# A change to a kernel

A Trainium2 kernel in Tile. Each change is traced through the code before it is run; then its result is given, and at the end why.

## The inputs

From the reference program:

~~~python
D_MODEL = 1024
BATCH = 1
SEQ = 1024
DEPTH = 1
MIX_WIDTH = D_MODEL
ATTN_WIDTH = MIX_WIDTH // 2
POOL_WIDTH = MIX_WIDTH - ATTN_WIDTH
HEAD_DIM = 64
N_HEADS = ATTN_WIDTH // HEAD_DIM
POOL_WINDOWS = (2, 4, 8, 16)
N_POOL_GROUPS = len(POOL_WINDOWS)
POOL_GROUP = POOL_WIDTH // N_POOL_GROUPS
D_FF = 4 * D_MODEL
PLE_DIM = 256
Q_BLOCK = 128
LN_EPS = 1e-5
RMS_EPS = 1e-6
DN_ALPHA = float((2 * DEPTH) ** 0.25)
DN_BETA = float((8 * DEPTH) ** -0.25)
PROJ_WIDTH = 3 * ATTN_WIDTH + POOL_WIDTH
kernel_name = "hymba_stickbreak_pool_deepnorm"
_first_inputs = setup_inputs
_narrow_inputs = setup_inputs
~~~

The reference program's inputs, by name, type and shape:

~~~text
x: float32 [1, 1024, 1024]
p: float32 [1, 1, 1024, 256]
emb_ln_g: float32 [1024]
emb_ln_b: float32 [1024]
w_in: float32 [1, 1024, 2048]
attn_out_g: float32 [1, 512]
w_pool: float32 [1, 4, 128, 128]
pool_scale: float32 [1, 512]
w_out: float32 [1, 1024, 1024]
ln1_g: float32 [1, 1024]
ln1_b: float32 [1, 1024]
w_up: float32 [1, 1024, 4096]
w_down: float32 [1, 4096, 1024]
ln2_g: float32 [1, 1024]
ln2_b: float32 [1, 1024]
w_ple: float32 [1, 256, 1024]
w_ple_gate: float32 [1, 1024, 1024]
ln3_g: float32 [1, 1024]
ln3_b: float32 [1, 1024]
~~~

## The kernel

This version passes the check below. Parts that the changes do not touch are left out, as marked.

~~~python
from contextlib import ExitStack
import concourse.bass as bass
import concourse.tile as tile
from concourse import mybir
from concourse.masks import make_identity
from concourse._compat import with_exitstack
F32 = mybir.dt.float32
F32R = mybir.dt.float32r
AF = mybir.ActivationFunctionType
ALU = mybir.AluOpType
AX = mybir.AxisListType
PSUM = bass.MemoryType.PSUM
DRAM = bass.MemoryType.DRAM
P = 128
S = 1024
D = 1024
NT = S // P
NK = D // P
CH = 512
NH = 8
HD = 64
FF = 4096
NF = FF // P
WINDOWS = (2, 4, 8, 16)
PAD = 16
ALPHA = float(2 ** 0.25)
LN_EPS = 1e-5
RMS_EPS = 1e-6
@with_exitstack
def hymba_layer(ctx: ExitStack, tc: tile.TileContext, x, p, emb_g, emb_b, w_in, attn_g, w_pool,
# ... lines 31 to 33 left out
    V, A, G, T = nc.vector, nc.scalar, nc.gpsimd, nc.tensor
    x, out, p = x[0], out[0], p[0, 0]
    w_in, w_pool, w_out, w_up, w_down = w_in[0], w_pool[0], w_out[0], w_up[0], w_down[0]
    w_ple, w_gate = w_ple[0], w_gate[0]
    const = ctx.enter_context(tc.tile_pool(name="const", bufs=1))
    small = ctx.enter_context(tc.tile_pool(name="small", bufs=4))
    sb = ctx.enter_context(tc.tile_pool(name="sb", bufs=1))
    pspool = ctx.enter_context(tc.tile_pool(name="ps", bufs=1, space=PSUM))
    dram = ctx.enter_context(tc.tile_pool(name="dram", bufs=1, space=DRAM))
    BUFS = {"X": 8, "K": 14, "ra": 6, "at": 4, "VS": 3, "DG": 1, "wr": 2, "wt": 4}
    def slot(tag, name, dt=F32):
        return sb.tile([P, 1024], dt, name=name, tag=tag, bufs=BUFS[tag])
    def big(name):
        return sb.tile([P, 2048], F32R, name=name, tag="X", bufs=BUFS["X"])
    def bank(tag, name="bk"):
        return pspool.tile([P, CH], F32, name=name, tag=tag, bufs=2)
    def split(src, h, l, eng=None):
        A.copy(out=h, in_=src)
        (eng or V).tensor_tensor(out=l, in0=src, in1=h.bitcast(F32), op=ALU.subtract)
    def mm3(ps, lh, ll, rh, rl, start, stop, **kw):
        T.matmul(ps, lhsT=lh, rhs=rh, start=start, stop=False, **kw)
        T.matmul(ps, lhsT=lh, rhs=rl, start=False, stop=False, **kw)
        T.matmul(ps, lhsT=ll, rhs=rh, start=False, stop=stop, **kw)
    def load(dst, src):
        nc.sync.dma_start(out=dst, in_=src)
    def load_split(src, h, l, shape=None, eng=None):
        raw = slot("wr", "wraw")
        load(raw.rearrange(*shape[:1], **shape[1]) if shape else raw, src)
        split(raw, h, l, eng)
    def load_rows(tag, vec, name):
        t = slot(tag, name)
        load(t, vec.unsqueeze(0).broadcast_to([P, D]))
        return t
    def col_block(w, c0):
        h, l = slot("wt", "wh", F32R), slot("wt", "wl", F32R)
        sh = ("p (k c) -> p k c", dict(c=P))
        load_split(w[:, c0:c0 + P].rearrange("(k p) c -> p k c", p=P), h, l, sh)
        return h.rearrange(sh[0], **sh[1]), l.rearrange(sh[0], **sh[1])
    def norm_stats(src, tag="", st=None):
        if st is None:
            st = small.tile([P, 2, 6], F32, name="st", tag="st" + tag)
            for n in range(2):
                V.bn_stats(out=st[:, n, :], in_=src[:, n * CH:(n + 1) * CH])
        mv = small.tile([P, 2], F32, name="mv", tag="mv" + tag)
        V.bn_aggr(out=mv, in_=st)
        var = small.tile([P, 1], F32, name="var", tag="var" + tag)
        V.tensor_scalar_add(out=var, in0=mv[:, 1:2], scalar1=LN_EPS)
        rs = small.tile([P, 1], F32, name="rs", tag="rs" + tag)
        G.tensor_tensor(out=rs, in0=var, in1=mhalf[:, 0:1], op=ALU.pow)
        return mv, rs
    def norm_apply(src, dst, g, b, stats, done=None):
        mv, rs = stats
        parts = [slice(0, CH), slice(CH, D)] if done else [slice(0, D)]
        for cs in parts:
            V.scalar_tensor_tensor(out=dst[:, cs], in0=src[:, cs], scalar=mv[:, 0:1],
                                   in1=g[:, cs], op0=ALU.subtract, op1=ALU.mult)
        for cs in parts:
            V.scalar_tensor_tensor(out=dst[:, cs], in0=dst[:, cs], scalar=rs, in1=b[:, cs],
                                   op0=ALU.mult, op1=ALU.add)
            if done:
                done(cs)
    def layer_norm(src, dst, g, b, tag="", st=None, done=None):
        norm_apply(src, dst, g, b, norm_stats(src, tag, st), done)
    def transposed(src, tags, k0, n):
        tp = bank(tags, "tp")
        for j in range(n):
            T.transpose(tp[:, j * P:(j + 1) * P], src[:, (k0 + j) * P:(k0 + j + 1) * P], ident)
        return tp[:, 0:n * P].rearrange("p (k t) -> p k t", t=P)
    ident = const.tile([P, P], F32, name="ident")
    make_identity(nc, ident)
    mhalf = const.tile([P, 16], F32, name="mhalf")
    V.memset(mhalf, -0.5)
    rc = const.tile([P, 16], F32, name="rc")
    for i in range(16):
        V.memset(rc[:, i:i + 1], 1.0 / (i + 1))
    hm = const.tile([P, 2], F32, name="hm")
    V.memset(hm, 0.0)
    V.memset(hm[0:HD, 0:1], 1.0 / HD)
    V.memset(hm[HD:P, 1:2], 1.0 / HD)
    eps = const.tile([P, 1], F32, name="eps")
    V.memset(eps, RMS_EPS)
    osc = const.tile([P, NK], F32, name="osc")
    xspill = dram.tile([NT, P, D], F32, name="xspill")
    xh = [[big("xh").rearrange("p (k t) -> p k t", t=CH) for _ in range(2)] for _ in range(2)]
    xl = [[big("xl").rearrange("p (k t) -> p k t", t=CH) for _ in range(2)] for _ in range(2)]
    def x_ap(parts, k, c):
        return parts[c][k // 4][:, k % 4, :]
    wv, xt, xn = [], {}, {}
# ... lines 122 to 124 left out
    vspill = dram.tile([NT, P, D], F32, name="vspill")
    mspill = dram.tile([NK, P, S], F32, name="mspill")
    def fetch0(i):
        xt[i] = slot("K", "xt")
        load(xt[i], x[i * P:(i + 1) * P, :])
    def fetch_wv(kk):
        load_split(w_in[kk * 256:(kk + 1) * 256, 1024:1536]
                   .rearrange("(k p) c -> p k c", p=P), *wv[kk],
                   ("p (k c) -> p k c", dict(c=CH)), G if kk else V)
    def norm0(i):
        xn[i] = slot("K", "xn")
        layer_norm(xt[i], xn[i], g0, b0)
        ts = slice(i % 4 * P, (i % 4 + 1) * P)
        for q in range(2):
            tp = transposed(xn[i], "b4", 4 * q, 4)
            split(tp, xh[i // 4][q][:, :, ts], xl[i // 4][q][:, :, ts])
    def values(i):
        ts = slice(i % 4 * P, (i % 4 + 1) * P)
        pv = bank("b0", "pv")
        for k in range(NK):
            wh, wl = wv[k // 2]
            cs = slice(k % 2 * CH, (k % 2 + 1) * CH)
            mm3(pv, x_ap(xh, k, i // 4)[:, ts], x_ap(xl, k, i // 4)[:, ts], wh[:, cs], wl[:, cs],
                k == 0, k == NK - 1)
        vst = slot("ra", "vst", F32R)
        parts = vst.rearrange("p (h w d) -> p h w d", w=2, d=HD)
        split(pv.rearrange("p (h d) -> p h d", d=HD), parts[:, :, 0, :], parts[:, :, 1, :])
        load(vspill[i], vst.bitcast(F32))
    class Stream:
        def __init__(self):
            self.parts, self.names, self.due, self.rate = [], [], 0.0, 0.0
        def add(self, steps, name=None):
            self.parts.append(steps)
            self.names.append(name)
        def run(self, n):
            while n > 0 and self.parts:
                if next(self.parts[0], None) is None:
                    self.parts.pop(0)
                    self.names.pop(0)
                else:
                    n -= 1
        def share(self, amount):
            self.due += amount * self.rate
            self.run(int(self.due))
            self.due -= int(self.due)
        def until(self, name):
            while name in self.names:
                self.run(1)
        def finish(self):
            self.run(1 << 30)
    fill = Stream()
    rows = [slice(0, HD), slice(HD, P)]
    blocks = []
    for pr in range(4):
        blocks += [pr * P, 512 + pr * P]
    blocks += [1536 + g * P for g in (3, 2, 1, 0)]
    loaded = {}
    def fetch(c0):
        if c0 not in loaded:
            loaded[c0] = col_block(w_in, c0)
    def proj_chunk(c0, c, evacuate):
        fetch(c0)
        wh, wl = loaded[c0]
        pq = bank("b0", "pq")
        for k in range(NK):
            mm3(pq, wh[:, k, :], wl[:, k, :], x_ap(xh, k, c), x_ap(xl, k, c),
                k == 0, k == NK - 1)
            if k == 1 and blocks.index(c0) + 1 < len(blocks):
                fetch(blocks[blocks.index(c0) + 1])
            if k == NK - 1:
                evacuate(slice(c * CH, (c + 1) * CH), pq)
            yield True
    def queries_keys(pr):
        t = {}
        def q_out(cs, pq):
            if "qs" not in t:
                t["qs"] = [slot("K", "qs", F32R) for _ in range(2)]
            for j in range(2):
                r, r2, qs = rows[j], rows[1 - j], t["qs"][j]
                A.copy(out=qs[r, cs], in_=pq[r])
                V.tensor_tensor(out=qs[r2, cs], in0=pq[r], in1=qs.bitcast(F32)[r, cs],
                                op=ALU.subtract)
        def k_out(cs, pq):
            if "kl" not in t:
                t["kl"] = [slot("K", "kl", F32R) for _ in range(2)]
                t["kh"] = [slot("K", "kh", F32R) for _ in range(2)]
                for j in range(2):
                    G.memset(t["kl"][j].bitcast(F32)[rows[1 - j], :], 0.0)
            for j in range(2):
                r, kh = rows[j], t["kh"][j]
                hf = kh.bitcast(F32)
                A.copy(out=kh[r, cs], in_=pq[r])
                V.tensor_tensor(out=t["kl"][j][r, cs], in0=pq[r], in1=hf[r, cs], op=ALU.subtract)
                nc.sync.dma_start(out=hf[rows[1 - j], cs], in_=hf[r, cs])
        for c in range(2):
            fill.add(proj_chunk(pr * P, c, q_out))
            fill.add(proj_chunk(512 + pr * P, c, k_out), (pr, c))
        return t
    def head_parts(t, j):
        return t["qs"][j], t["kh"][j], t["kl"][j]
    pspill = dram.tile([NT, P, D], F32, name="pspill")
    def embed_start(half):
        praw = slot("VS", "praw").rearrange("p (i e) -> p i e", e=256)
        load(praw, p[half * CH:(half + 1) * CH, :].rearrange("(i q) e -> q i e", q=P))
        if half == 0:
            for k in range(2):
                pw.append((slot("K", "pwh", F32R), slot("K", "pwl", F32R)))
                load_split(w_ple[k * P:(k + 1) * P, :], *pw[k])
        ph, pl = [slot("K", nm, F32R).rearrange("p (k t) -> p k t", t=CH) for nm in ("ph", "pl")]
        for i in range(4):
            ts = slice(i * P, (i + 1) * P)
            split(transposed(praw[:, i, :], "b6", 0, 2), ph[:, :, ts], pl[:, :, ts])
        pt.append((ph, pl))
    def embed(i):
        ts = slice(i % 4 * P, (i % 4 + 1) * P)
        ph, pl = pt[i // 4]
        pe = slot("wt" if i < 4 else "VS", "pe")
        for c in range(2):
            cs = slice(c * CH, (c + 1) * CH)
            ps = bank("b2", "pe")
            for k in range(2):
                mm3(ps, ph[:, k, ts], pl[:, k, ts], pw[k][0][:, cs], pw[k][1][:, cs],
                    k == 0, k == 1)
            A.copy(out=pe[:, cs], in_=ps)
        embedded[i] = pe
    def leave_embed(i):
        load(pspill[i], embedded[i])
    embedded = {}
    pw, pt = [], []
    heads = {pr: queries_keys(pr) for pr in range(4)}
    def leave0(i):
        load(xspill[i], xn[i])
    with tc.manual_schedule(engines={mybir.EngineType.SP}):
        embed_start(0)
        fetch0(0)
        g0 = load_rows("K", emb_g, "g0")
        b0 = load_rows("K", emb_b, "b0")
        fetch_wv(0)
        fetch_wv(1)
# ... lines 264 to 269 left out
    embed(1)
    load(osc[:, 0:4], attn_g[0].rearrange("(k p) -> p k", p=P))
    load(osc[:, 4:8], pool_scale[0].rearrange("(k p) -> p k", p=P))
    for i in range(NT):
        if i and i + 2 < NT:
            fetch0(i + 2)
        if i + 1 < NT:
            norm0(i + 1)
        if i == 2:
            embed_start(1)
        if i + 2 < NT:
            embed(i + 2)
        values(i)
# ... lines 283 to 286 left out
        if i:
            leave0(i)
            if i + 1 < NT:
                leave_embed(i + 1)
        if i in (4, 6):
            fill.run(8)
    fill.until((0, 0))
    diag = slot("DG", "diag")
    V.memset(diag, 0.0)
    V.tensor_copy(out=diag[:, S - P:S], in_=ident)
    oraw = {}
    RATES = (0.37, 0.6)
    AHEAD = 3
    def head_values(pr, j):
        vs, h = slot("VS", "vs", F32R), 2 * pr + j
        load(vs.bitcast(F32).rearrange("p (t d) -> p t d", d=P),
             vspill[:, :, h * P:(h + 1) * P].rearrange("t p d -> p t d"))
        return vs.rearrange("p (t d) -> p t d", d=P)
    class Tile:
        def __init__(self, pr, j, t):
            self.pr, self.j, self.t, self.n = pr, j, t, (t + 1) * P
    def weigh(k):
        if k.t == 0:
            k.vs = head_values(k.pr, k.j)
        else:
            k.vs = tiles[tiles.index(k) - 1].vs
        t, n = k.t, k.n
        qs, kh, kl = head_parts(heads[k.pr], k.j)
        if n <= CH:
            ra = slot("ra", "ra")
            rr, aa = ra[:, 0:CH], ra[:, CH:S]
        else:
            rr, aa = slot("ra", "rr"), slot("ra", "aa")
        for c in range(0, n, CH):
            e = min(n, c + CH)
            z = bank("b2", "z")[:, 0:e - c]
            T.matmul(z, lhsT=qs[:, t * P:(t + 1) * P], rhs=kh[:, c:e], start=True, stop=False)
            T.matmul(z, lhsT=qs[:, t * P:(t + 1) * P], rhs=kl[:, c:e], start=False, stop=True)
            A.activation(out=rr[:, c:e], in_=z, func=AF.Sigmoid, scale=-0.125)
            A.activation(out=aa[:, c:e], in_=z, func=AF.Sigmoid, scale=0.125)
        V.tensor_tensor_scan(out=rr[:, 0:n][:, ::-1], data0=rr[:, 0:n][:, ::-1],
                             data1=diag[:, S - n:S][:, ::-1], initial=0.0,
                             op0=ALU.mult, op1=ALU.add)
        G.tensor_tensor(out=aa[:, 0:n - 1], in0=aa[:, 0:n - 1], in1=rr[:, 1:n], op=ALU.mult)
        G.memset(aa[:, n - 1:n], 0.0)
        k.aa = aa
    def turn(k):
        if k.t % 2 == 0:
            k.parts = []
            for c in range(0, k.t + 2, 4):
                k.parts.append([slot("at", nm, F32R).rearrange("p (k t) -> p k t", t=2 * P)
                                for nm in ("ath", "atl")])
        else:
            k.parts = tiles[tiles.index(k) - 1].parts
        us = slice(k.t % 2 * P, (k.t % 2 + 1) * P)
        for c in range(0, k.t + 1, 4):
            m = min(4, k.t + 1 - c)
            tr = transposed(k.aa, "b4", c, m)
            h, l = k.parts[c // 4]
            split(tr, h[:, 0:m, us], l[:, 0:m, us])
    def gather(k):
        o, nb = bank("b6", "o"), k.t + 1
        todo = [(i, 0) for i in range(nb)] + [(i, 1) for i in range(nb)][::-1]
        for n, (i, w) in enumerate(todo):
            s0 = P if i == nb - 1 else 0
            T.matmul(o[:, s0:2 * P], lhsT=k.vs[:, i, :],
                     rhs=k.parts[i // 4][w][:, i % 4, s0:2 * P],
                     start=(n == 0), stop=(n == len(todo) - 1))
        ob = small.tile([HD, 2 * P], F32, name="ob", bufs=2)
        A.copy(out=ob, in_=o[HD:P, 0:2 * P])
        if k.pr not in oraw:
            oraw[k.pr] = slot("K", "oraw")
        V.tensor_tensor(out=oraw[k.pr][rows[k.j], (k.t - 1) * P:(k.t + 1) * P],
                        in0=o[0:HD, 0:2 * P], in1=ob, op=ALU.add)
    def rms_square(pr):
        sq[pr] = slot("ra", "sq")
        A.activation(out=sq[pr], in_=oraw[pr], func=AF.Square)
    def rms_stats(pr):
        pm = bank("b6", "pm")[:, 0:2 * NT]
        for i in range(NT):
            T.matmul(pm[:, 2 * i:2 * i + 2], lhsT=sq[pr][:, i * P:(i + 1) * P], rhs=hm,
                     start=True, stop=True)
        rs = small.tile([P, 2 * NT], F32, name="rms", bufs=2)
        A.activation(out=rs, in_=pm, func=AF.Identity, bias=eps)
        G.tensor_tensor(out=rs, in0=rs, in1=mhalf, op=ALU.pow)
        ms[pr] = slot("K", "ms")
        G.tensor_copy(out=ms[pr].rearrange("p (n d) -> p n d", d=HD),
                      in_=rs.unsqueeze(2).broadcast_to([P, 2 * NT, HD]))
    def rms_apply(pr, c):
        cs = slice(c * CH, (c + 1) * CH)
        pb = bank("b6", "pb")
        for i in range(4):
            T.transpose(pb[:, i * P:(i + 1) * P],
                        ms[pr][:, (4 * c + i) * P:(4 * c + i + 1) * P], ident)
        V.scalar_tensor_tensor(out=oraw[pr][:, cs], in0=oraw[pr][:, cs],
                               scalar=osc[:, pr:pr + 1], in1=pb, op0=ALU.mult, op1=ALU.mult)
        if pr < 3 and c:
            load(mspill[pr], oraw[pr])
    pooled = {}
    def pool_steps(g):
        t = {}
        def u_out(cs, pq):
            if not t:
                t["h"], t["l"] = slot("K", "uh", F32R), slot("K", "ul", F32R)
            split(pq, t["h"][:, cs], t["l"][:, cs])
        return [proj_chunk(1536 + g * P, c, u_out) for c in range(2)] + [pool_group(g, t)]
    def pool_group(g, t):
        uh, ul = t["h"], t["l"]
        w = WINDOWS[g]
        wpr = small.tile([P, P], F32, name="wpr", bufs=1)
        load(wpr, w_pool[g])
        wph = small.tile([P, P], F32R, name="wph", bufs=1)
        wpl = small.tile([P, P], F32R, name="wpl", bufs=1)
        split(wpr, wph, wpl)
        y = slot("K", "y")
        for c in range(2):
            cs = slice(c * CH, (c + 1) * CH)
            pp = bank("b0", "pp")
            mm3(pp, wph, wpl, uh[:, cs], ul[:, cs], True, True)
            A.activation(out=y[:, cs], in_=pp, func=AF.Identity, scale=osc[:, 4 + g:5 + g])
            yield True
        s, n = y, 1
        while n < w:
            s2 = slot("K", "s2")
            G.tensor_tensor(out=s2[:, n:], in0=s[:, n:], in1=s[:, 0:S - n], op=ALU.add)
            A.copy(out=s2[:, 0:n], in_=s[:, 0:n])
            s, n = s2, 2 * n
        d = pooled[g] = slot("K", "pooled")
        V.scalar_tensor_tensor(out=d, in0=s, scalar=1.0 / w, in1=y, op0=ALU.mult,
                               op1=ALU.subtract)
        e = small.tile([P, 16], F32, name="e", bufs=2)
        V.tensor_tensor(out=e[:, 0:w - 1], in0=s[:, 0:w - 1], in1=rc[:, 0:w - 1], op=ALU.mult)
        V.tensor_tensor(out=d[:, 0:w - 1], in0=e[:, 0:w - 1], in1=y[:, 0:w - 1],
                        op=ALU.subtract)
        if g:
            load(mspill[4 + g], d)
    sq, ms = {}, {}
    tiles = [Tile(pr, j, t) for pr in range(4) for j in range(2) for t in range(NT)]
    groups = [pool_steps(g) for g in (3, 2, 1, 0)]
    for g in range(4):
        fill.add(groups[g][0])
        if g:
            fill.add(groups[g - 1][2])
        fill.add(groups[g][1])
    fill.add(groups[3][2])
    later = {}
    with tc.manual_schedule(engines={mybir.EngineType.PE}):
        for n in range(-AHEAD, len(tiles)):
            if n >= 0:
                k = tiles[n]
                turn(k)
            if n + AHEAD < len(tiles):
                ahead = tiles[min(n + AHEAD + 1, len(tiles) - 1)]
                if ahead.j == 0 and ahead.t % 4 == 0:
                    fill.until((ahead.pr, ahead.t // 4))
                weigh(tiles[n + AHEAD])
            fill.rate = RATES[0] if n < 48 else RATES[1]
            if n < 0:
                fill.run(3)
            else:
                fill.share(k.n / P + 1.5)
                if k.t % 2:
                    gather(k)
                for f, *args in later.pop(n, ()):
                    f(*args)
                if k.j == 1 and k.t == NT - 1:
                    rms_square(k.pr)
                    later.setdefault(n + 2, []).append((rms_stats, k.pr))
                    later.setdefault(n + 8, []).append((rms_apply, k.pr, 0))
                    later.setdefault(n + 10, []).append((rms_apply, k.pr, 1))
        fill.run(4)
        rms_stats(3)
        fill.finish()
        rms_apply(3, 0)
        rms_apply(3, 1)
    mixh, mixl = {}, {}
    NG = NF // 2
    korder = (7, 6, 5, 4, 0, 1, 2, 3)
    def mix(k):
        both = big("mix")
        mixh[k], mixl[k] = both[:, 0:S], both[:, S:2 * S]
        raw = pooled[0] if k == 4 else oraw[3] if k == 3 else None
        if raw is None:
            raw = slot("K", "mraw")
            load(raw, mspill[k])
        split(raw, mixh[k], mixl[k])
    OPS = {"p1": ("a11", "b11"), "p2": ("a12", "b21"), "p3": ("s4", "b22"), "p4": ("a22", "t4"),
           "p5": ("s1", "t1"), "p6": ("s2", "t2"), "p7": ("s3", "t3")}
    L, R = slice(0, CH), slice(CH, S)
    def tt(eng, o, i0, i1, op=ALU.subtract):
        eng.tensor_tensor(out=o, in0=i0, in1=i1, op=op)
    xb = {}
    def x_pair(name):
        xb[name] = [[slot("K", name + w, F32R).rearrange("p (k t) -> p k t", t=CH)
                     for _ in range(2)] for w in "hl"]
    def x_op(name, k):
        h, l = xb[name]
        if name[0] == "t":
            return h[:, k, :], l[:, k, :]
        return h[k // 2][:, k % 2, :], l[k // 2][:, k % 2, :]
    def x_split(name, tp, ts):
        h, l = xb[name]
        for m in range(2):
            split(tp[:, 2 * m:2 * m + 2, :], h[m][:, :, ts], l[m][:, :, ts])
    xval = {}
    tokens = "p (k t) -> p k t"
    def normed(i, tps):
        t = i % 4
        ts = slice(t * P, (t + 1) * P)
        xval[i] = slot("ra" if i < 6 else "K", "xval")
        if i < 4:
            for cs, name, tp in zip((L, R), ("b11", "b21"), tps):
                A.copy(out=xval[i][:, cs].rearrange(tokens, t=P), in_=tp)
                x_split(name, tp, ts)
            return
        x_sum("t1", t, tps)
        x_sum("t2", t, tps)
        if i > 5:
            x_parts("t2", t)
        x_split("b22", tps[1], ts)
    def x_sum(name, t, tps=None, eng=V):
        b11, b21, t1, t2 = [xval[i][:, cs] for i in (t, t + 4) for cs in (L, R)]
        v = lambda u: u.rearrange(tokens, t=P)
        if name == "t1":
            tt(V, v(t1), tps[0], v(b11))
        elif name == "t2":
            tt(V, v(t2), tps[1], v(t1))
        elif name == "t3":
            tt(eng, b11, t2, b11)
        else:
            tt(eng, b21, b21, t2)
    def x_parts(name, t, eng=V):
        if name not in xb:
            xb[name] = [big(name + w).rearrange(tokens, t=CH) for w in "hl"]
        b11, b21, t1, t2 = [xval[i][:, cs] for i in (t, t + 4) for cs in (L, R)]
        ts = slice(t * P, (t + 1) * P)
        split({"t1": t1, "t2": t2, "t3": b11, "t4": b21}[name].rearrange(tokens, t=P),
              xb[name][0][:, :, ts], xb[name][1][:, :, ts], eng)
    wraw, wop = {}, {}
    def up_load(g, f):
        wraw[g, f] = slot("wr" if f == 0 else "DG", "uraw")
        load(wraw[g, f].rearrange("p (k c) -> p k c", c=P),
             w_up[:, (2 * g + f) * P:(2 * g + f + 1) * P].rearrange("(k p) c -> p k c", p=P))
    def up_high(g, names, val, tag):
        h, l = slot(tag, "uh", F32R), slot(tag, "ul", F32R)
        A.copy(out=h, in_=val)
        for name, cs in zip(names, (L, R)):
            wop[g, name] = h[:, cs], l[:, cs]
        return lambda: tt(V, l, val, h.bitcast(F32))
    lows = {}
    def up_first_high(g, tag="at"):
        lows[g, 0] = up_high(g, ("a11", "a12"), wraw[g, 0], tag)
    def up_s21(g):
        r1, r2 = wraw[g, 0], wraw[g, 1]
        s21 = wraw[g, 2] = slot("VS", "s21")
        tt(V, s21[:, R], r2[:, L], r2[:, R], ALU.add)
        tt(V, s21[:, L], s21[:, R], r1[:, L])
    def up_s21_high(g):
        lows[g, 1] = up_high(g, ("s2", "s1"), wraw[g, 2], "wt")
    def up_s3(g):
        tt(V, wraw[g, 1][:, L], wraw[g, 0][:, L], wraw[g, 1][:, L])
    def up_s3_high(g):
        lows[g, 2] = up_high(g, ("s3", "a22"), wraw[g, 1], "wt")
    def up_s4(g):
        tt(V, wraw[g, 0][:, R], wraw[g, 0][:, R], wraw[g, 2][:, L])
    def up_s4_high(g):
        both = slot("VS", "s4", F32R)
        wop[g, "s4"] = both[:, L], both[:, R]
        val = wraw[g, 0][:, R]
        A.copy(out=both[:, L], in_=val)
        lows[g, 3] = lambda: tt(V, both[:, R], val, both.bitcast(F32)[:, L])
    hspill = dram.tile([NG, P, 7 * CH], F32, name="hspill")
    tspill = dram.tile([NG, P, 4 * CH], F32, name="tspill")
    rspill = dram.tile([NT, P, D], F32, name="rspill")
    dsum = {}
    def down_fetch(g):
        dsum[g] = [slot("K", "draw") for _ in range(2)]
        for f in range(2):
            load(dsum[g][f], w_down[(2 * g + f) * P:(2 * g + f + 1) * P, :])
    def down_sums(g):
        r = dsum[g]
        tt(G, r[0][:, L], r[0][:, R], r[0][:, L])
        tt(G, r[0][:, R], r[1][:, R], r[0][:, R])
        tt(G, r[1][:, R], r[1][:, R], r[0][:, L])
        tt(G, r[1][:, L], r[1][:, L], r[1][:, R])
    def down_out(g):
        for n, (f, cs) in enumerate(((1, R), (0, L), (0, R), (1, L))):
            load(tspill[g, :, n * CH:(n + 1) * CH], dsum[g][f][:, cs])
    hid, ups = {}, {}
    def hidden(g, n):
        if (g, n) not in hid:
            hid[g, n] = slot("ra", "hid%d" % n)
        return hid[g, n]
    def square(o):
        A.activation(out=o, in_=o, func=AF.Square)
    def relu2(o, src=None):
        A.activation(out=o, in_=o if src is None else src, func=AF.Relu)
        square(o)
    def quarter(g, name):
        n, cs = {"a11": (0, L), "a12": (0, R), "s2": (1, L), "s1": (1, R), "s4": (2, L),
                 "s3": (2, R), "a22": (3, L), "a21": (3, R)}[name]
        return hidden(g, n)[:, cs]
    def up(g, name):
        a, b = OPS[name]
        wh, wl = wop[g, a]
# ... lines 592 to 601 left out
    def keep(g, name):
        A.copy(out=quarter(g, name), in_=ups[g, "A"])
    def take(g, name, key):
        o = quarter(g, name)
        tt(V, o, ups[g, key], o, ALU.add)
    def hidden_sums(g, n):
        q = lambda name: quarter(g, name)
        if n == 0:
            tt(V, q("s1"), q("a21"), q("a22"), ALU.add)
            tt(V, q("s2"), q("s1"), q("a11"))
        else:
            tt(V, q("s4"), q("a12"), q("s2"))
            tt(V, q("s3"), q("a11"), q("a21"))
    def hidden_out(g, n):
        load(hspill[g, :, n * S:min(n * S + S, 7 * CH)],
             hidden(g, n)[:, L] if n == 3 else hidden(g, n))
# ... lines 618 to 623 left out
    engines = {"V": V, "G": G}
    takes = ("VVVVVVVV", "GVGVGVGV", "GGGGGGVG")
    for i in range(3):
        xr[i] = slot("at", "xr")
        load(xr[i], xspill[i])
    for r0 in range(0, NT, 3):
        tiles = range(r0, min(NT, r0 + 3))
        acc = {(i, c): bank(accs[i - r0], "acc") for i in tiles for c in range(2)}
        if r0 == 3:
            x_pair("b22")
        for n, k in enumerate(korder):
            wh, wl = slot("wt", "wh", F32R), slot("wt", "wl", F32R)
            load_split(w_out[k * P:(k + 1) * P, :], wh, wl, eng=engines[takes[r0 // 3][n]])
            if r0 == 0:
                mix(k)
            for i in tiles:
                ts = slice(i * P, (i + 1) * P)
                for c in range(2):
                    cs = slice(c * CH, (c + 1) * CH)
                    mm3(acc[i, c], mixh[k][:, ts], mixl[k][:, ts], wh[:, cs], wl[:, cs],
                        n == 0, n == NK - 1)
        if r0 + 3 >= NT:
            for name in ("t2", "t1", "t3", "t4"):
                for t in range(2):
# ... lines 648 to 655 left out
            lows[0, 0]()
            up_first_high(1, "wt")
            up_s21(0)
            break
        for i in tiles:
            for c in range(2):
                cs = slice(c * CH, (c + 1) * CH)
                V.scalar_tensor_tensor(out=xr[i][:, cs], in0=xr[i][:, cs], scalar=ALPHA,
                                       in1=acc[i, c], op0=ALU.mult, op1=ALU.add)
            layer_norm(xr[i], xr[i], g1, b1)
            tps = [transposed(xr[i], "b6", 4 * q, 4) for q in range(2)]
            normed(i, tps)
            load(rspill[i], xr[i])
            if i + 3 < NT:
                xr[i + 3] = slot("at", "xr")
                load(xr[i + 3], xspill[i + 3])
    ET = mybir.EngineType
    with tc.manual_schedule(engines={ET.PE, ET.DVE, ET.Activation, ET.Pool}):
        stats = {}
        for i in (6, 7):
            for c in range(2):
                cs = slice(c * CH, (c + 1) * CH)
                V.scalar_tensor_tensor(out=xr[i][:, cs], in0=xr[i][:, cs], scalar=ALPHA,
                                       in1=acc[i, c], op0=ALU.mult, op1=ALU.add)
            stats[i] = norm_stats(xr[i])
        lows[1, 0]()
# ... lines 682 to 693 left out
        up(1, "p2")
        tps = [transposed(xr[6], "b6", 4 * q, 4) for q in range(2)]
        normed(6, tps)
        lows[0, 1]()
        tps = [transposed(xr[7], "b2", 4 * q, 4) for q in range(2)]
        normed(7, tps)
        for i in (6, 7):
            load(rspill[i], xr[i])
        for t in (2, 3):
            x_sum("t4", t, eng=G)
# ... lines 704 to 718 left out
    NS = NG // 2
# ... lines 720 to 755 left out
    def down_low(s, j, q):
        tt(V, *dlow[2 * s + q, j])
    xtags = ["DG", "VS", "VS", "VS", "ra", "ra", "ra", "ra"]
    xres = {}
    def fetch_rows(i):
        xres[i] = slot(xtags[i], f"xres{i}")
        load(xres[i], rspill[i])
    ALL = {ET.PE, ET.DVE, ET.Activation, ET.Pool, ET.SP}
    started = set()
    def into(r, t, c, src):
        i, cs = 4 * r + t, slice(c * CH, (c + 1) * CH)
        if (i, c) in started:
            V.tensor_tensor(out=xres[i][:, cs], in0=xres[i][:, cs], in1=src, op=ALU.add)
        else:
            started.add((i, c))
            V.scalar_tensor_tensor(out=xres[i][:, cs], in0=xres[i][:, cs], scalar=ALPHA,
                                   in1=src, op0=ALU.mult, op1=ALU.add)
# ... lines 773 to 790 left out
    SEQ = [("p1", t) for t in range(4)]
    SEQ += [(name, t) for t in range(4) for name in ("p2", "p6")]
    SEQ += [(name, t) for name in ("p5", "p3", "p7", "p4") for t in range(4)]
    PLAN = {0: [("h", 0, 2, 0)], 1: [("d", 1, 1, 0)], 2: [("l", 0, 2, 0), ("d", 1, 0, 0)],
# ... lines 795 to 801 left out
    FIRST = {6: [("h", 0, 2, 0)], 8: [("l", 0, 2, 0), ("h", 0, 2, 1)], 10: [("l", 0, 2, 1)],
# ... lines 803 to 808 left out
    def beside(s, n):
        plan = (PLAN if s else FIRST).get(n, ())
        for what, nx, j, q in plan:
            if s + nx < NS:
                acts[what](s + nx, j, q)
    with tc.manual_schedule(engines=ALL):
# ... lines 815 to 921 left out
    def gate_rest(k):
        h, l = gw[k]
        G.tensor_tensor(out=l, in0=graw[k], in1=h.bitcast(F32), op=ALU.subtract)
    def gate_weights(k):
        if k < 4:
            gw.append((slot(next(tags), "gwh", F32R), slot(next(tags), "gwl", F32R)))
        else:
            both = big("gw")
            gw.append((both[:, 0:D], both[:, D:2 * D]))
        graw.append(slot("ra" if k % 4 < 2 else "wr", "graw"))
        load(graw[k], w_gate[k * P:(k + 1) * P, :])
        A.copy(out=gw[k][0], in_=graw[k])
# ... lines 934 to 937 left out
    def norm2(i):
        layer_norm(xres[i], xres[i], g2, b2, "2")
    def turn2(i):
        both = big("x2")
        x2[i] = [both[:, w * S:(w + 1) * S].rearrange("p (k t) -> p k t", t=P) for w in range(2)]
        tps = [transposed(xres[i], "b0", 4 * q, 4) for q in range(2)]
        for q, tp in enumerate(tps):
            A.copy(out=x2[i][0][:, 4 * q:4 * q + 4, :], in_=tp)
        return tps
    def rest2(i, tps):
        for q, tp in enumerate(tps):
            ks = slice(4 * q, 4 * q + 4)
            V.tensor_tensor(out=x2[i][1][:, ks, :], in0=tp, in1=x2[i][0].bitcast(F32)[:, ks, :],
                            op=ALU.subtract)
    def gate(i, sg, pe, cs, c, eng):
        (xh2, xl2) = x2[i]
        pg = bank("b6" if c % 2 else "b4", "pg")[:, 0:cs.stop - cs.start]
        for k in range(NK):
            mm3(pg, xh2[:, k, :], xl2[:, k, :], gw[k][0][:, cs], gw[k][1][:, cs],
                k == 0, k == NK - 1)
        A.activation(out=sg[:, cs], in_=pg, func=AF.Sigmoid)
        eng.tensor_tensor(out=sg[:, cs], in0=sg[:, cs], in1=pe[:, cs], op=ALU.mult)
    def merge(i, sg, cs):
        V.scalar_tensor_tensor(out=xres[i][:, cs], in0=xres[i][:, cs], scalar=ALPHA,
                               in1=sg[:, cs], op0=ALU.mult, op1=ALU.add)
    def store(i, cs):
        load(out[i * P:(i + 1) * P, cs], xres[i][:, cs])
    halves = (slice(0, CH), slice(CH, D))
    quarters = [slice(c, c + 256) for c in range(0, D, 256)]
    with tc.manual_schedule(engines={mybir.EngineType.PE, mybir.EngineType.DVE}):
# ... lines 968 to 974 left out
        with tc.manual_schedule(engines={mybir.EngineType.Pool}):
# ... lines 976 to 1008 left out
        st = small.tile([P, 4, 6], F32, name="st", tag="st4")
        for c, cs in enumerate(quarters):
# ... lines 1011 to 1014 left out
_INS = ['x', 'p', 'emb_ln_g', 'emb_ln_b', 'w_in', 'attn_out_g', 'w_pool', 'pool_scale', 'w_out',
        'ln1_g', 'ln1_b', 'w_up', 'w_down', 'ln2_g', 'ln2_b', 'w_ple', 'w_ple_gate',
        'ln3_g', 'ln3_b']
_OUTS = [((1, 1024, 1024), 'float32')]
def kernel(**inputs):
# ... lines 1020 to 1025 left out
    arrays, args = {}, []
    for name in _INS:
        a = _np.ascontiguousarray(inputs[name])
        arrays[f"in_{name}_dram"] = a
        args.append(nc.dram_tensor(f"in_{name}_dram", a.shape, _mybir.dt.from_np(a.dtype), kind="ExternalInput").ap())
    for i, (shape, dtype) in enumerate(_OUTS):
        dt = _mybir.dt.from_np(_np.dtype(dtype))
        args.append(nc.dram_tensor(f"out_{i}_dram", shape, dt, kind="ExternalOutput").ap())
# ... lines 1034 to 1039 left out
~~~

## The check

Each version is built for the chip and then run in the instruction-level simulator with its race detector on. The run must end, and the outputs must be finite and agree with the reference within bounds. A version can fail by a data race, a semaphore race, a deadlock, NaN or inf, wrong values, a read of memory that it has not written, or a refusal by the build. The simulator fills memory that was never written with NaN and refuses most reads of bytes that still belong to an earlier tile. Tile gives a tile its slot at its first write; tiles of one tag take their slots in the order in which the code first writes them, while other ready work may be reordered; a deadlock over slots is found when the kernel is built.

## Change 1, to the kernel above

~~~diff
--- before.py
+++ after.py
@@ -64,11 +64,6 @@
         t = slot(tag, name)
         load(t, vec.unsqueeze(0).broadcast_to([P, D]))
         return t
-    def col_block(w, c0):
-        h, l = slot("wt", "wh", F32R), slot("wt", "wl", F32R)
-        sh = ("p (k c) -> p k c", dict(c=P))
-        load_split(w[:, c0:c0 + P].rearrange("(k p) c -> p k c", p=P), h, l, sh)
-        return h.rearrange(sh[0], **sh[1]), l.rearrange(sh[0], **sh[1])
     def norm_stats(src, tag="", st=None):
         if st is None:
             st = small.tile([P, 2, 6], F32, name="st", tag="st" + tag)
@@ -174,36 +169,70 @@
             self.run(1 << 30)
     fill = Stream()
     rows = [slice(0, HD), slice(HD, P)]
-    blocks = []
-    for pr in range(4):
-        blocks += [pr * P, 512 + pr * P]
-    blocks += [1536 + g * P for g in (3, 2, 1, 0)]
-    loaded = {}
-    def fetch(c0):
-        if c0 not in loaded:
-            loaded[c0] = col_block(w_in, c0)
+    later_on = []
+    def flush():
+        while later_on:
+            later_on.pop(0)()
+    class Blocks:
+        def __init__(self):
+            self.seq, self.raw, self.parts, self.todo, self.made = [], {}, {}, [], []
+        def add(self, c0):
+            self.seq.append(c0)
+            if c0 not in self.todo:
+                self.todo.append(c0)
+            return len(self.seq) - 1
+        def fetch(self):
+            n = len(self.raw)
+            if n < len(self.todo):
+                c0 = self.todo[n]
+                self.raw[c0] = slot("wr", "wraw")
+                load(self.raw[c0].rearrange("p (k c) -> p k c", c=P),
+                     w_in[:, c0:c0 + P].rearrange("(k p) c -> p k c", p=P))
+        def start(self, n):
+            while (len(self.made) < len(self.todo) and
+                   sum(c0 in self.seq[n:] for c0 in self.made) < 2):
+                c0 = self.todo[len(self.made)]
+                if c0 not in self.raw:
+                    self.fetch()
+                h, l = slot("wt", "wh", F32R), slot("wt", "wl", F32R)
+                A.copy(out=h, in_=self.raw[c0])
+                def low(c0=c0, h=h, l=l):
+                    V.tensor_tensor(out=l, in0=self.raw[c0], in1=h.bitcast(F32), op=ALU.subtract)
+                    self.fetch()
+                if len(self.made) == 0:
+                    low()
+                else:
+                    later_on.append(low)
+                self.made.append(c0)
+                self.parts[c0] = [u.rearrange("p (k c) -> p k c", c=P) for u in (h, l)]
+    win = Blocks()
     def proj_chunk(c0, c, evacuate):
-        fetch(c0)
-        wh, wl = loaded[c0]
-        pq = bank("b0", "pq")
-        for k in range(NK):
-            mm3(pq, wh[:, k, :], wl[:, k, :], x_ap(xh, k, c), x_ap(xl, k, c),
-                k == 0, k == NK - 1)
-            if k == 1 and blocks.index(c0) + 1 < len(blocks):
-                fetch(blocks[blocks.index(c0) + 1])
-            if k == NK - 1:
-                evacuate(slice(c * CH, (c + 1) * CH), pq)
-            yield True
-    def queries_keys(pr):
-        t = {}
+        n = win.add(c0)
+        def steps():
+            win.start(n)
+            wh, wl = win.parts[c0]
+            pq = bank("b0", "pq")
+            for k in range(NK):
+                mm3(pq, wh[:, k, :], wl[:, k, :], x_ap(xh, k, c), x_ap(xl, k, c),
+                    k == 0, k == NK - 1)
+                if k == NK - 1:
+                    evacuate(slice(c * CH, (c + 1) * CH), pq)
+                yield True
+        return steps()
+    heads = {pr: {} for pr in range(4)}
+    def queries(pr, c):
+        t = heads[pr]
         def q_out(cs, pq):
             if "qs" not in t:
                 t["qs"] = [slot("K", "qs", F32R) for _ in range(2)]
             for j in range(2):
                 r, r2, qs = rows[j], rows[1 - j], t["qs"][j]
                 A.copy(out=qs[r, cs], in_=pq[r])
-                V.tensor_tensor(out=qs[r2, cs], in0=pq[r], in1=qs.bitcast(F32)[r, cs],
-                                op=ALU.subtract)
+                later_on.append(lambda r=r, r2=r2, qs=qs: V.tensor_tensor(
+                    out=qs[r2, cs], in0=pq[r], in1=qs.bitcast(F32)[r, cs], op=ALU.subtract))
+        fill.add(proj_chunk(pr * P, c, q_out))
+    def keys(pr, c):
+        t = heads[pr]
         def k_out(cs, pq):
             if "kl" not in t:
                 t["kl"] = [slot("K", "kl", F32R) for _ in range(2)]
@@ -211,15 +240,18 @@
                 for j in range(2):
                     G.memset(t["kl"][j].bitcast(F32)[rows[1 - j], :], 0.0)
             for j in range(2):
-                r, kh = rows[j], t["kh"][j]
+                r, kh, kl = rows[j], t["kh"][j], t["kl"][j]
                 hf = kh.bitcast(F32)
                 A.copy(out=kh[r, cs], in_=pq[r])
-                V.tensor_tensor(out=t["kl"][j][r, cs], in0=pq[r], in1=hf[r, cs], op=ALU.subtract)
+                later_on.append(lambda r=r, hf=hf, kl=kl: V.tensor_tensor(
+                    out=kl[r, cs], in0=pq[r], in1=hf[r, cs], op=ALU.subtract))
                 nc.sync.dma_start(out=hf[rows[1 - j], cs], in_=hf[r, cs])
+        fill.add(proj_chunk(512 + pr * P, c, k_out), (pr, c))
+    def queries_keys(pr):
         for c in range(2):
-            fill.add(proj_chunk(pr * P, c, q_out))
-            fill.add(proj_chunk(512 + pr * P, c, k_out), (pr, c))
-        return t
+            queries(pr, c)
+        for c in range(2):
+            keys(pr, c)
     def head_parts(t, j):
         return t["qs"][j], t["kh"][j], t["kl"][j]
     pspill = dram.tile([NT, P, D], F32, name="pspill")
@@ -251,7 +283,7 @@
         load(pspill[i], embedded[i])
     embedded = {}
     pw, pt = [], []
-    heads = {pr: queries_keys(pr) for pr in range(4)}
+    queries_keys(0)
     def leave0(i):
         load(xspill[i], xn[i])
     with tc.manual_schedule(engines={mybir.EngineType.SP}):
@@ -290,12 +322,13 @@
                 leave_embed(i + 1)
         if i in (4, 6):
             fill.run(8)
+            flush()
     fill.until((0, 0))
+    flush()
     diag = slot("DG", "diag")
     V.memset(diag, 0.0)
     V.tensor_copy(out=diag[:, S - P:S], in_=ident)
     oraw = {}
-    RATES = (0.37, 0.6)
     AHEAD = 3
     def head_values(pr, j):
         vs, h = slot("VS", "vs", F32R), 2 * pr + j
@@ -305,7 +338,7 @@
     class Tile:
         def __init__(self, pr, j, t):
             self.pr, self.j, self.t, self.n = pr, j, t, (t + 1) * P
-    def weigh(k):
+    def score(k):
         if k.t == 0:
             k.vs = head_values(k.pr, k.j)
         else:
@@ -317,6 +350,7 @@
             rr, aa = ra[:, 0:CH], ra[:, CH:S]
         else:
             rr, aa = slot("ra", "rr"), slot("ra", "aa")
+        k.rr, k.aa = rr, aa
         for c in range(0, n, CH):
             e = min(n, c + CH)
             z = bank("b2", "z")[:, 0:e - c]
@@ -324,12 +358,15 @@
             T.matmul(z, lhsT=qs[:, t * P:(t + 1) * P], rhs=kl[:, c:e], start=False, stop=True)
             A.activation(out=rr[:, c:e], in_=z, func=AF.Sigmoid, scale=-0.125)
             A.activation(out=aa[:, c:e], in_=z, func=AF.Sigmoid, scale=0.125)
+            if c + CH < n:
+                fill.run(1)
+    def weigh(k):
+        rr, aa, n = k.rr, k.aa, k.n
         V.tensor_tensor_scan(out=rr[:, 0:n][:, ::-1], data0=rr[:, 0:n][:, ::-1],
                              data1=diag[:, S - n:S][:, ::-1], initial=0.0,
                              op0=ALU.mult, op1=ALU.add)
         G.tensor_tensor(out=aa[:, 0:n - 1], in0=aa[:, 0:n - 1], in1=rr[:, 1:n], op=ALU.mult)
         G.memset(aa[:, n - 1:n], 0.0)
-        k.aa = aa
     def turn(k):
         if k.t % 2 == 0:
             k.parts = []
@@ -356,61 +393,77 @@
         A.copy(out=ob, in_=o[HD:P, 0:2 * P])
         if k.pr not in oraw:
             oraw[k.pr] = slot("K", "oraw")
-        V.tensor_tensor(out=oraw[k.pr][rows[k.j], (k.t - 1) * P:(k.t + 1) * P],
-                        in0=o[0:HD, 0:2 * P], in1=ob, op=ALU.add)
-    def rms_square(pr):
-        sq[pr] = slot("ra", "sq")
-        A.activation(out=sq[pr], in_=oraw[pr], func=AF.Square)
-    def rms_stats(pr):
-        pm = bank("b6", "pm")[:, 0:2 * NT]
-        for i in range(NT):
-            T.matmul(pm[:, 2 * i:2 * i + 2], lhsT=sq[pr][:, i * P:(i + 1) * P], rhs=hm,
-                     start=True, stop=True)
-        rs = small.tile([P, 2 * NT], F32, name="rms", bufs=2)
+        raw, k0 = oraw[k.pr][rows[k.j], (k.t - 1) * P:(k.t + 1) * P], o[0:HD, 0:2 * P]
+        later_on.append(lambda: V.tensor_tensor(out=raw, in0=k0, in1=ob, op=ALU.add))
+    def half(c):
+        return slice(c * CH, (c + 1) * CH)
+    def rms_square(pr, c):
+        if pr not in sq:
+            sq[pr], ms[pr] = slot("ra", "sq"), slot("VS", "ms")
+        A.activation(out=sq[pr][:, half(c)], in_=oraw[pr][:, half(c)], func=AF.Square)
+    def rms_stats(pr, c):
+        pm = bank("b6", "pm")[:, 0:NT]
+        for i in range(4):
+            T.matmul(pm[:, 2 * i:2 * i + 2], lhsT=sq[pr][:, (4 * c + i) * P:(4 * c + i + 1) * P],
+                     rhs=hm, start=True, stop=True)
+        rs = small.tile([P, NT], F32, name="rms", bufs=2)
         A.activation(out=rs, in_=pm, func=AF.Identity, bias=eps)
-        G.tensor_tensor(out=rs, in0=rs, in1=mhalf, op=ALU.pow)
-        ms[pr] = slot("K", "ms")
-        G.tensor_copy(out=ms[pr].rearrange("p (n d) -> p n d", d=HD),
-                      in_=rs.unsqueeze(2).broadcast_to([P, 2 * NT, HD]))
+        G.tensor_tensor(out=rs, in0=rs, in1=mhalf[:, 0:NT], op=ALU.pow)
+        G.tensor_copy(out=ms[pr][:, half(c)].rearrange("p (n d) -> p n d", d=HD),
+                      in_=rs.unsqueeze(2).broadcast_to([P, NT, HD]))
     def rms_apply(pr, c):
-        cs = slice(c * CH, (c + 1) * CH)
         pb = bank("b6", "pb")
         for i in range(4):
             T.transpose(pb[:, i * P:(i + 1) * P],
                         ms[pr][:, (4 * c + i) * P:(4 * c + i + 1) * P], ident)
-        V.scalar_tensor_tensor(out=oraw[pr][:, cs], in0=oraw[pr][:, cs],
-                               scalar=osc[:, pr:pr + 1], in1=pb, op0=ALU.mult, op1=ALU.mult)
-        if pr < 3 and c:
-            load(mspill[pr], oraw[pr])
+        def scale():
+            V.scalar_tensor_tensor(out=oraw[pr][:, half(c)], in0=oraw[pr][:, half(c)],
+                                   scalar=osc[:, pr:pr + 1], in1=pb, op0=ALU.mult, op1=ALU.mult)
+            load(mspill[pr, :, half(c)], oraw[pr][:, half(c)])
+        later_on.append(scale)
     pooled = {}
-    def pool_steps(g):
-        t = {}
+    pool_work = []
+    pooling = {}
+    def pool_chunk(g, c):
+        t = pooling.setdefault(g, {})
         def u_out(cs, pq):
             if not t:
                 t["h"], t["l"] = slot("K", "uh", F32R), slot("K", "ul", F32R)
-            split(pq, t["h"][:, cs], t["l"][:, cs])
-        return [proj_chunk(1536 + g * P, c, u_out) for c in range(2)] + [pool_group(g, t)]
-    def pool_group(g, t):
-        uh, ul = t["h"], t["l"]
-        w = WINDOWS[g]
+            h, l = t["h"][:, cs], t["l"][:, cs]
+            A.copy(out=h, in_=pq)
+            later_on.append(lambda: V.tensor_tensor(out=l, in0=pq, in1=h.bitcast(F32),
+                                                    op=ALU.subtract))
+        fill.add(proj_chunk(1536 + g * P, c, u_out))
+    def pool_map(g):
+        t, w = pooling[g], WINDOWS[g]
         wpr = small.tile([P, P], F32, name="wpr", bufs=1)
         load(wpr, w_pool[g])
         wph = small.tile([P, P], F32R, name="wph", bufs=1)
         wpl = small.tile([P, P], F32R, name="wpl", bufs=1)
-        split(wpr, wph, wpl)
-        y = slot("K", "y")
-        for c in range(2):
-            cs = slice(c * CH, (c + 1) * CH)
-            pp = bank("b0", "pp")
-            mm3(pp, wph, wpl, uh[:, cs], ul[:, cs], True, True)
-            A.activation(out=y[:, cs], in_=pp, func=AF.Identity, scale=osc[:, 4 + g:5 + g])
-            yield True
-        s, n = y, 1
-        while n < w:
-            s2 = slot("K", "s2")
-            G.tensor_tensor(out=s2[:, n:], in0=s[:, n:], in1=s[:, 0:S - n], op=ALU.add)
-            A.copy(out=s2[:, 0:n], in_=s[:, 0:n])
-            s, n = s2, 2 * n
+        def steps():
+            A.copy(out=wph, in_=wpr)
+            V.tensor_tensor(out=wpl, in0=wpr, in1=wph.bitcast(F32), op=ALU.subtract)
+            y = slot("K", "y")
+            for c in range(2):
+                cs = half(c)
+                pp = bank("b0", "pp")
+                mm3(pp, wph, wpl, t["h"][:, cs], t["l"][:, cs], True, True)
+                A.activation(out=y[:, cs], in_=pp, func=AF.Identity, scale=osc[:, 4 + g:5 + g])
+                if c:
+                    n = 1
+                    while n < w:
+                        pool_work.append(lambda n=n: pool_sum(g, y, n))
+                        n *= 2
+                    pool_work.append(lambda: pool_less(g, y))
+                yield True
+        fill.add(steps())
+    def pool_sum(g, y, n):
+        s = y if n == 1 else pooling[g]["s"]
+        s2 = pooling[g]["s"] = slot("K", "s2")
+        G.tensor_tensor(out=s2[:, n:], in0=s[:, n:], in1=s[:, 0:S - n], op=ALU.add)
+        A.copy(out=s2[:, 0:n], in_=s[:, 0:n])
+    def pool_less(g, y):
+        s, w = pooling[g]["s"], WINDOWS[g]
         d = pooled[g] = slot("K", "pooled")
         V.scalar_tensor_tensor(out=d, in0=s, scalar=1.0 / w, in1=y, op0=ALU.mult,
                                op1=ALU.subtract)
@@ -418,57 +471,73 @@
         V.tensor_tensor(out=e[:, 0:w - 1], in0=s[:, 0:w - 1], in1=rc[:, 0:w - 1], op=ALU.mult)
         V.tensor_tensor(out=d[:, 0:w - 1], in0=e[:, 0:w - 1], in1=y[:, 0:w - 1],
                         op=ALU.subtract)
-        if g:
-            load(mspill[4 + g], d)
+        load(mspill[4 + g], d)
     sq, ms = {}, {}
     tiles = [Tile(pr, j, t) for pr in range(4) for j in range(2) for t in range(NT)]
-    groups = [pool_steps(g) for g in (3, 2, 1, 0)]
-    for g in range(4):
-        fill.add(groups[g][0])
-        if g:
-            fill.add(groups[g - 1][2])
-        fill.add(groups[g][1])
-    fill.add(groups[3][2])
+    for pr, g in ((1, 3), (2, 2), (3, None)):
+        if g is not None:
+            for c in range(2):
+                pool_chunk(g, c)
+        queries(pr, 0)
+        if g is not None:
+            pool_map(g)
+        queries(pr, 1)
+        for c in range(2):
+            keys(pr, c)
+    pool_chunk(1, 0)
+    pool_chunk(1, 1)
+    pool_chunk(0, 0)
+    pool_map(1)
+    pool_chunk(0, 1)
+    RATES = (3.3, 3.3, 2.05, 3.4)
+    ET = mybir.EngineType
     later = {}
-    with tc.manual_schedule(engines={mybir.EngineType.PE}):
+    with tc.manual_schedule(engines={ET.PE, ET.DVE, ET.Activation, ET.Pool}):
         for n in range(-AHEAD, len(tiles)):
             if n >= 0:
                 k = tiles[n]
                 turn(k)
+            if 0 <= n + AHEAD - 1 < len(tiles):
+                weigh(tiles[n + AHEAD - 1])
+            flush()
+            if pool_work:
+                pool_work.pop(0)()
+            for f, *args in later.pop(n, ()):
+                f(*args)
             if n + AHEAD < len(tiles):
                 ahead = tiles[min(n + AHEAD + 1, len(tiles) - 1)]
                 if ahead.j == 0 and ahead.t % 4 == 0:
                     fill.until((ahead.pr, ahead.t // 4))
-                weigh(tiles[n + AHEAD])
-            fill.rate = RATES[0] if n < 48 else RATES[1]
+                score(tiles[n + AHEAD])
             if n < 0:
                 fill.run(3)
-            else:
-                fill.share(k.n / P + 1.5)
-                if k.t % 2:
-                    gather(k)
-                for f, *args in later.pop(n, ()):
-                    f(*args)
-                if k.j == 1 and k.t == NT - 1:
-                    rms_square(k.pr)
-                    later.setdefault(n + 2, []).append((rms_stats, k.pr))
-                    later.setdefault(n + 8, []).append((rms_apply, k.pr, 0))
-                    later.setdefault(n + 10, []).append((rms_apply, k.pr, 1))
-        fill.run(4)
-        rms_stats(3)
-        fill.finish()
-        rms_apply(3, 0)
-        rms_apply(3, 1)
+                continue
+            fill.rate = RATES[n // 16]
+            fill.share(1)
+            if n == 60:
+                pool_map(0)
+                fill.finish()
+            if k.t % 2:
+                gather(k)
+            if k.j == 1 and k.t in (3, 7):
+                c = k.t // 4
+                for m, f in ((1, rms_square), (2, rms_stats), (4, rms_apply)):
+                    later.setdefault(n + m, []).append((f, k.pr, c))
+        flush()
+        while pool_work:
+            pool_work.pop(0)()
+        for n in sorted(later):
+            for f, *args in later[n]:
+                f(*args)
+            flush()
     mixh, mixl = {}, {}
     NG = NF // 2
     korder = (7, 6, 5, 4, 0, 1, 2, 3)
     def mix(k):
         both = big("mix")
         mixh[k], mixl[k] = both[:, 0:S], both[:, S:2 * S]
-        raw = pooled[0] if k == 4 else oraw[3] if k == 3 else None
-        if raw is None:
-            raw = slot("K", "mraw")
-            load(raw, mspill[k])
+        raw = slot("K", "mraw")
+        load(raw, mspill[k])
         split(raw, mixh[k], mixl[k])
     OPS = {"p1": ("a11", "b11"), "p2": ("a12", "b21"), "p3": ("s4", "b22"), "p4": ("a22", "t4"),
            "p5": ("s1", "t1"), "p6": ("s2", "t2"), "p7": ("s3", "t3")}
@@ -669,7 +738,6 @@
             if i + 3 < NT:
                 xr[i + 3] = slot("at", "xr")
                 load(xr[i + 3], xspill[i + 3])
-    ET = mybir.EngineType
     with tc.manual_schedule(engines={ET.PE, ET.DVE, ET.Activation, ET.Pool}):
         stats = {}
         for i in (6, 7):
~~~

### Trace

1. Hunks in order.
- `col_block` is removed.
- `later_on`/`flush` defer VectorE work. `Blocks` loads `w_in` columns into `wr` (2 slots) and splits them into `wt` (4), with the low half deferred except for the first block.
- `q_out` and `k_out` defer their subtracts from `pq` (`b0`, 2 banks). The chunk order becomes q, q, k, k.
- Only `queries_keys(0)` is queued before the first loop, with flushes after `fill.run(8)` and `fill.until`.
- `weigh` splits into `score` and `weigh`, with an extra `fill.run(1)` for tiles with t ≥ 4.
- `gather` defers its add from `o` (`b6`). RMS runs per half, `ms` moves to `VS` (3), and every pair spills to `mspill`.
- Pooling splits into `pool_chunk`, `pool_map` (single-slot `wpr`, `wph`, `wpl`) and `pool_work` (tag `K`, 14).
- The stream order and rates are new, and the manual schedule covers PE, DVE, Activation and Pool.
- `mix` always reads `mspill`, and `ET` moves up.

Lines 264 to 269 and 283 to 286 are left out, as are parts of down, down_high, down_load and kernel; nothing is assumed of them.

2. `Blocks` in the first loop. Here `seq = [0, 0, 512, 512]` and `todo = [0, 512]`.
- At i = 4, `start(0)` fetches block 0, copies `h` and runs `low()` at once, which fetches block 512. Block 512 gets its `h` and a deferred `low`, which the `flush()` after `fill.run(8)` writes, before any key matmul.
- At i = 6, chunk q0/c1 reads `xh[1]`, completed by `norm0(7)` earlier in that trip.
- `fill.until((0, 0))` runs the eight steps of k0/c0. The name is still queued, so one more `run(1)` pops it and, with `n` still 1, takes the first step of k0/c1.
- So `start(3)` executes now, while `len(self.made) == len(self.todo) == 2`, and it prepares nothing ahead.

3. Is the low half of the next block written before its first matmul? The remaining chunks are added afterwards, so `todo` continues 1920, 128, 640, and so on.
- At n = -3, `fill.run(3)` covers k0/c1 steps 2 to 4, and at n = -2 steps 5 to 7.
- At n = -1 it covers step 8, pops the chunk, and enters the chunk of pool group 3, which calls `start(4)`.
- Neither 0 nor 512 is in `seq[4:]`, so block 1920 is fetched and `A.copy(out=h, ...)` is traced. `len(self.made)` is 2, so `later_on.append(low)` is taken.
- `mm3` for k = 0 and k = 1 follows in the same `fill.run(3)`. Its third matmul, `T.matmul(ps, lhsT=ll, rhs=rh, ...)`, reads `wl[:, 0, :]`.
- The only writer of that tile, `V.tensor_tensor(out=l, ...)`, is traced at the `flush()` of n = 0, after these reads.

The `wt` slots have already held `pe` tiles and the halves of blocks 0 and 512. The matmul therefore reads bytes that this `wl` has not written, whatever the schedule.

4. Later blocks. Count stream steps P from the start of block 1920, with P = 2 after n = -1. Each trip adds the rate, plus 1 when (n+3) mod 8 ≥ 4. P after n = 0 to 12 is 5, 9, 13, 18, 22, 25, 29, 32, 35, 40, 44, 48, 52.
- Every later block is made at least eight steps before use (640 at step 17, used at step 35), and a trip takes at most five steps, so a flush intervenes.
- `until((1, 0))` at n = 12 needs step 43, which is already past.
- At n = 28 pair 2 needs step 93, and P exceeds 100 by then. At n = 44 pair 3 needs step 125, and P is 155.

These waits run no burst of steps.

5. Do the deferred `pq` reads block `b0`?
- q1/c0 ends at step 24 and `pp` c0 is step 25, both at n = 5. `pp` c1 comes at n = 6, after the flush.
- q2/c0 ends at step 74, the end of n = 18, and both `pp` steps follow the flush of n = 19.
- At n = 44, steps 156 (last of pool 0/c0), 157 and 158 share one trip. The unflushed `pq` holds one bank, and the first `pp` is released by its `A.activation`, which waits on nothing later. The second `pp` can take that bank, so no cycle is forced.
- The stream ends at step 166 during n = 48, so `pool_map(0)` at n = 60 finds both halves of `ul` flushed.

6. Bank `b6`. `gather` takes `o` at odd n and its add is flushed at n+1.
- `rms_square` at n = 12 follows that flush, so `oraw[0][:, 0:512]` is complete for both heads.
- `pm` at n = 13 and `pb` at n = 15 each share the trip with one `o`, which makes two tiles for two banks. `scale` is flushed at n = 16, before `pm` at n = 17.
- `pm` is 8 columns for four matmuls of 2, and `rs` and `mhalf[:, 0:NT]` are 8 wide. The broadcast `[P, 8, 64]` fills 512 columns. GpSimd touches SBUF only.
- The tail runs `later[64]`, `later[65]` and `later[67]` with a flush after each.

7. Slot counts.
- `ra` at n = 12 holds `sq`, `aa` of tile 13, both tiles of 14 and both of 15, which is 6 of 6. The `aa` of tile 12 was released by `turn`.
- `VS` at n = 13 holds the values of heads 1 and 2 and `ms[0]`, 3 of 3. `ms[0]` is released at n = 19, before head 3 loads at n = 21.
- `K` at n = 11 holds 3 tiles of head (0,1), `oraw`, 2 `qs`, `y`, `s2`, 4 key tiles and `pooled`, which is 13 of 14.
- Where a `low` issues the next fetch, `wr` has its older tile released by that `low`; `start(4)` issues its own fetches, after the `low` of both earlier blocks.
- The three early `wpr` loads share one slot on the unscheduled SP queue and are written in the order 3, 2, 1, which is also the order of use.

8. `mix` now reads `mspill[3]` and `mspill[4]`. `scale` stores both halves for every pair, and `pool_less` stores every group, including g = 0 (works at n = 61 and 62). All eight rows are written before `mix`.

9. Weighing. The slot counts are tight but close, and the `b0` case at n = 44 has a way out. The one certain fault is in step 3: at n = -1 the matmuls of block 1920 read `wl` before its deferred writer is traced. The Trainium skill does not say how the build treats a read traced before a tile's first write, so a refusal or a slot deadlock at build is possible. On the printed lines, the forecast is that the simulator stops at a read of `wt` bytes still belonging to an earlier tile.

Verdict before the run: it reads memory that it has not written, or goes out of bounds (chance of passing: 6 in 100).

### Result

The version read memory that it had not written, or went out of bounds.

~~~text
RuntimeError: Attempt to read data for sbuf tensor wl_997 (id: 138) accessed memory that's potentially conflicting with
  - wh_658 (line 45, id: 99)
~~~

## Trying a fix

Step 3 found this fault: `wl_997` (id 138) is the low half of block 1920, read at n = -1 before its deferred write. `wh_658` (line 45, id 99) is an earlier high half whose bytes still hold that slot, likely block 0's or 512's. The block needed now must write its low half immediately.

~~~diff
--- before.py
+++ after.py
@@ -200,5 +200,5 @@
                     V.tensor_tensor(out=l, in0=self.raw[c0], in1=h.bitcast(F32), op=ALU.subtract)
                     self.fetch()
-                if len(self.made) == 0:
+                if c0 == self.seq[n]:
                     low()
                 else:
~~~

`start(0)` behaves as before. In `start(4)` block 1920 equals `seq[4]`, so `wl` is written before the first `mm3`, and that `low` fetches block 128, which stays deferred and is flushed at n = 0. No tile is added, and the early subtract waits only for earlier work. By count, later blocks are made two chunks ahead. A tight `K` count, 14 of 14 near n = 34, or a race hidden so far remains the risk. Chance of passing: 77 in 100.

The patched version passed the check.

The pass confirms the forecast: block 1920's low half is now written before its first `mm3`, and no second fault showed in the simulator; the patched version was not run on a chip. It cures the fault and gives up only the deferral for a block made at its first use. A block made ahead but still unflushed at use stays uncovered, so a higher rate or a `fill.until` burst that reaches its use before a flush would call for a flush in `start`. The `K` count of 14 was not tested alone.

## Why change 1 failed

The rule comes from the code: a deferred writer must be traced before the first matmul that reads its tile. `later_on.append(low)` relies on the look-ahead in `Blocks.start`, which can prepare only what `todo` holds at the time of the call. In the original kernel `load_split` wrote both halves inside `col_block`, before any read. A chip would be harmed too (not run): the code multiplies stale bytes in place of the low weights and adds them into `pq`.

The trace in hindsight. The forecast was right. Step 3 decided it, resting on step 2's overrun into `start(3)`. Step 4 is off by one at n = 9: in floating point the tenth addition of 3.3 leaves `due` just below 4, so that trip shares 3 steps and P is 39, not 40; it is 44 again after n = 10. Its later conclusions hold: P is 109 after n = 27, before `until((2, 0))` is called at n = 28, so step 93 is past. Step 7's "13 of 14" for `K` counted only the attention and pooling tiles; holders in the left-out lines were not seen. The result settles step 9's doubt: the build accepted the read traced before the first write, and the simulator stopped on it. The patched version's pass fits the trace, which named no second fault.

To carry over. When a write is deferred to a queue that is flushed later and a look-ahead is meant to cover the delay, run the stream by hand, above all where its work list is extended, and check that the deferred write is traced before the first instruction that reads the tile.
